# A change to a kernel

A Trainium2 kernel in raw Bass. Each change is traced through the code before it is run; then its result is given, and at the end why.

## The inputs

From the reference program:

~~~python
D_MODEL = 1024
BATCH = 1
SEQ = 256
DEPTH = 2
DEC_BATCH = 8
DEC_SEQ = 4
PAST_LEN = 2048
PAGE_SIZE = 128
CHUNK = 128
A_GROUPS = 8
A_GROUP_DIM = 128
D_A = A_GROUPS * A_GROUP_DIM
D_B = D_MODEL
CONV_W = 31
N_MEM = 256
M_HEADS = 4
M_HEAD_DIM = 256
D_M = M_HEADS * M_HEAD_DIM
PEER_HEADS = 8
PEER_KEY_DIM = 128
PEER_HALF = PEER_KEY_DIM // 2
N_KEYS = 128
N_EXPERTS = N_KEYS * N_KEYS
PEER_TOPK = 16
PEER_BLOCK = 256
EPS = 1e-6
SPLITS = [D_A, 2 * D_A, 2 * D_A + D_B, 2 * D_A + 2 * D_B, 2 * D_A + 2 * D_B + D_M,
          2 * D_A + 2 * D_B + D_M + D_MODEL, 2 * D_A + 2 * D_B + D_M + 2 * D_MODEL]
D_IN = 2 * D_A + 2 * D_B + D_M + 3 * D_MODEL
kernel_name = 'hybrid_sgu_conformer_peer_decoder_step'
_drawn_inputs = setup_inputs
def setup_inputs(seed: int = 0) -> dict:
    key = jax.random.key(seed)
    ks = iter(jax.random.split(key, 40))
    f32 = jnp.float32
    def nrm(shape, scale):
        return jax.random.normal(next(ks), shape, f32) * scale
    def gain(shape):
        return 1.0 + 0.05 * jax.random.normal(next(ks), shape, f32)
    return {
        'x_prompt': nrm((BATCH, SEQ, D_MODEL), 1.0),
        'x_sample': nrm((DEC_BATCH, DEC_SEQ, D_MODEL), 1.0),
        'mem_prompt': nrm((BATCH, N_MEM, D_MODEL), 1.0),
        'cache_mem_k': nrm((DEPTH, DEC_BATCH, N_MEM, M_HEADS, M_HEAD_DIM), 1.0),
        'cache_mem_v': nrm((DEPTH, DEC_BATCH, N_MEM, M_HEADS, M_HEAD_DIM), 1.0),
        'state_conv': nrm((DEPTH, DEC_BATCH, CONV_W - 1, D_B), 0.5),
        'norm_mix_g': gain((DEPTH, D_MODEL)),
        'w_in': nrm((DEPTH, D_MODEL, D_IN), D_MODEL ** -0.5),
        'a_ln_g': gain((DEPTH, D_A)),
        'a_ln_b': nrm((DEPTH, D_A), 0.02),
        'a_ws': nrm((DEPTH, A_GROUPS, CHUNK, CHUNK), 0.5 * CHUNK ** -0.5),
        'a_bs': gain((DEPTH, A_GROUPS, CHUNK)),
        'b_conv_w': nrm((DEPTH, CONV_W, D_B), CONV_W ** -0.5),
        'b_conv_b': nrm((DEPTH, D_B), 0.02),
        'b_ln_g': gain((DEPTH, D_B)),
        'b_ln_b': nrm((DEPTH, D_B), 0.02),
        'mem_norm_g': gain((DEPTH, D_MODEL)),
        'w_mem_k': nrm((DEPTH, D_MODEL, D_M), D_MODEL ** -0.5),
        'w_mem_v': nrm((DEPTH, D_MODEL, D_M), D_MODEL ** -0.5),
        'w_o_a': nrm((DEPTH, D_A, D_MODEL), D_A ** -0.5),
        'w_o_b': nrm((DEPTH, D_B, D_MODEL), D_B ** -0.5),
        'w_o_m': nrm((DEPTH, D_M, D_MODEL), D_M ** -0.5),
        'w_out': nrm((DEPTH, D_MODEL, D_MODEL), 0.5 * D_MODEL ** -0.5),
        'norm_ffn_g': gain((DEPTH, D_MODEL)),
        'peer_wq': nrm((DEPTH, D_MODEL, PEER_HEADS * PEER_KEY_DIM), D_MODEL ** -0.5),
        'peer_keys': nrm((DEPTH, PEER_HEADS, 2, N_KEYS, PEER_HALF), PEER_HALF ** -0.5),
        'peer_u': nrm((DEPTH, N_EXPERTS, D_MODEL), D_MODEL ** -0.5),
        'peer_v': nrm((DEPTH, N_EXPERTS, D_MODEL), (PEER_HEADS * PEER_TOPK) ** -0.5),
        'final_norm_g': gain((D_MODEL,)),
    }
def setup_inputs(seed=0):
    import zlib
    import numpy as np
    out = dict(_drawn_inputs(seed))
    spreads = {}
    factors = {'a_ln_b': 2.787,
     'a_bs': 4.172,
     'b_conv_b': 4.812,
     'b_ln_g': 3.731,
     'b_ln_b': 8.0,
     'norm_ffn_g': 3.812}
    for name, (base, spread) in spreads.items():
        noise = np.random.default_rng([zlib.crc32(name.encode()), seed]).standard_normal(out[name].shape)
        drawn = base * np.exp(spread * noise) if base else spread * noise
        out[name] = __import__('jax').numpy.asarray(drawn.astype(out[name].dtype))
    for name, factor in factors.items():
        out[name] = (out[name] * factor).astype(out[name].dtype)
    return out
~~~

## The kernel

This version passes the check below. Parts that the changes do not touch are left out, as marked.

~~~python
from contextlib import ExitStack
import numpy as np
import concourse.bass as bass
from concourse import mybir
F32 = mybir.dt.float32
U32 = mybir.dt.uint32
ALU = mybir.AluOpType
ACT = mybir.ActivationFunctionType
AX = mybir.AxisListType
P = 128
DEPTH = 2
D = 1024
KB = D // P
# ... lines 14 to 16 left out
CONV_W = 31
PAST = CONV_W - 1
M = 256
HEADS, HD = 4, 256
EPS = 1e-6
PH, NK, TOPK = 8, 128, 16
NEXP = NK * NK
NEG = -3.0e38
PORTIONS = 2 * DEPTH
COLS = (P, P + T_S)
TB = ((0,), (1, 2))
GROUPS = (4, 5)
STEPS = (8, 10)
FIRST = [sum(STEPS[i % 2] for i in range(m)) for m in range(PORTIONS + 1)]
NSTEP = FIRST[PORTIONS]
PAIRS = 8
SLOTS = 5
SCORE_SLOTS = 10
GROUP = []
# ... lines 36 to 59 left out
PER = dict(
# ... lines 61 to 68 left out
    conv=(1, 1), pe_csum=(1, 1), cd=(1, 1), csq=(1, 1), pe_csq=(1, 1), cvar=(1, 1), rt_c=(1, 1), cn=(1, 1), yb=(8, 8),
    pe_mg=(24, 0), pe_proj=(0, 24), gsig=(6, 24), mg=(6, 24), pe_mt=(2, 0), mt=(2, 0), pe_out=(4, 4), xo=(4, 4),
# ... lines 71 to 79 stand in the diff
               "ua": ("pe_ua", i + 1), "out": ("pe_out", i + 1), "wq": ("pe_wq", i + 1)}[kind]
    return name, at(name, m, k)
# ... lines 82 to 118 left out
PLACE = []
# ... lines 120 to 141 left out
    place = PLACE[m % 2]
# ... lines 143 to 153 left out
def build(nc, x_in, consts_in, mem_in, cache_in, state_in, w_in, small_in, vecs_in, fing_in, ws_in, wss_in,
          keys_in, uv_in, y_out, memk_out, memv_out, convp_out, convs_out, vn_out):
    with ExitStack() as ctx:
        def sb(name, shape, dt=F32):
            return ctx.enter_context(nc.sbuf_tensor(name, shape, dt))
        def sem(name):
            return ctx.enter_context(nc.semaphore(name))
        S = {name: sem("s_" + name) for name in tuple(PER) + RUN}
        w_landed = [sem(f"w_landed{i}") for i in range(RING)]
        uv_landed = [sem(f"uv_landed{i}") for i in range(SLOTS)]
# ... lines 164 to 169 stand in the diff
        k_stored, v_stored, k_landed, v_landed = sem("k_stored"), sem("v_stored"), sem("k_landed"), sem("v_landed")
        fing_landed, y_rows = sem("fing_landed"), sem("y_rows")
        spread_landed = sem("spread_landed")
        conv_stored, vn_stored, y_stored = sem("conv_stored"), sem("vn_stored"), sem("y_stored")
        sq_y, ms_y, rt_y, one_set = sem("sq_y"), sem("ms_y"), sem("rt_y"), sem("one_set")
        pe_last, u_landed = sem("pe_last"), sem("u_landed")
        uv_region = sb("uv", [P, 2 * SLOTS * 2 * D])
        uvbuf = [uv_region[:, 2 * D * i:2 * D * (i + 1)] for i in range(2 * SLOTS)]
        ring_region = sb("ring", [P, RING * 2 * D])
        ring = [ring_region[:, 2 * D * i:2 * D * (i + 1)] for i in range(RING)]
        kept_region = sb("kept", [P, len(KEPT) * 2 * D])
        kept = [kept_region[:, 2 * D * i:2 * D * (i + 1)] for i in range(len(KEPT))]
        keys_buf = sb("keys", [P, D])
        x = sb("x", [P, TILES, D])
        consts = sb("consts", [P, 2 * P + 32 + 16])
# ... lines 185 to 196 stand in the diff
        merged_flat = merged[:, :, :].rearrange("p c t -> p (c t)")
        prob = [merged_flat[:, M * i:M * (i + 1)] for i in range(2)]
        probT = [merged_flat[:, M * (2 + i):M * (3 + i)] for i in range(2)]
        osel = merged_flat[:, 4 * M:5 * M]
        merged_rows = merged_flat[:, 0:D]
# ... lines 202 to 226 left out
        pqT = phase[:, 0:KB * COLS[1]].rearrange("p (c t) -> p c t", c=KB)
        xnf_s = phase[0:T_S, KB * COLS[1]:KB * COLS[1] + D]
        fing = phase[:, 0:D]
        xnf_p = sb("xnf", [P, D])
        xnf = [xnf_p[:, :], xnf_s]
        scores = sb("scores", [P, SCORE_SLOTS, 256])
        pick = sb("pick", [P, 512 + 244])
        cand, rest, onehot = pick[:, 0:256], pick[:, 256:512], pick[:, 0:512]
# ... lines 235 to 238 left out
        top_v, top_if, cand_v, ab_f = cut(32), cut(32), cut(16), cut(32)
        pick_k = ab_f
        eid_f, gexp, gate, hid, gel = cut(16), cut(16), cut(32), cut(32), cut(32)
# ... lines 242 to 248 stand in the diff
        bnst = stat[:, 26:38]
        one, root_one = stat[:, 50:51], stat[:, 51:52]
# ... lines 251 to 256 left out
        ids = idx_u[:, 0:32]
        top_i = idx_u[:, 32:64]
        cand_i = idx_u[:, 64:80]
        ab_u = idx_u[:, 80:112]
        bank = [ctx.enter_context(nc.psum_tensor(f"bank{i}", [P, 512], F32)) for i in range(8)]
        vbank, turn, s_bank, t_bank = bank[0:2], bank[2:5], bank[5:7], bank[7]
        def score_bank(m, k):
            return (t_bank, turn[1] if m else vbank[1]) if k % 2 else s_bank
        block = ctx.enter_context(nc.Block())
        ROWS = (P, T_S)
        def landed(m, kind, i):
            if (m, kind, i) in EARLY:
                return early_landed[i], 16
            if (kind, i) in KEPT:
                return kept_landed[KEPT.index((kind, i))], 16 * (m // 2 + 1)
            if kind == "keys":
                return keys_landed, 16 * (m // 2 + 1)
            n = ITEM[m, kind, i]
            return w_landed[n % RING], 16 * (n // RING + 1)
        def dense(m, name):
            return turn[TURN[m % 2][name][0] % 3]
        def two(out, n):
            return out[:, :].rearrange("p (b c) -> p b c", b=2)[:, :, 0:n]
        def buf(m, kind, i):
            if (m, kind, i) in EARLY:
                return uvbuf[6 + i]
            if (kind, i) in KEPT:
                return kept[KEPT.index((kind, i))]
            return ring[ITEM[m, kind, i] % RING]
        @block.sync
        def _(sp):
            def load(m, kind, i):
# ... lines 289 to 291 left out
                if kind == "keys":
                    if m % 2 == 0:
                        if m:
                            sp.wait_ge(S["pe_sc"], at("pe_sc", m, 0))
                        sp.dma_start(keys_buf[:, :], keys_in[P * l:P * (l + 1), :]).then_inc(keys_landed, 16)
# ... lines 297 to 318 left out
            for m in range(PORTIONS):
                l, p = m // 2, m % 2
                rows_l = slice(P * l, P * (l + 1))
                if p == 0:
                    if m:
                        sp.wait_ge(S["yb"], at("yb", m, 0))
                        sp.wait_ge(S["pe_sgu"], at("pe_sgu", m, 0))
                        sp.wait_ge(S["pe_ffn"], at("pe_ffn", m, 0))
                    sp.dma_start(small[:, :], small_in[rows_l, :]).then_inc(small_landed, 16)
                    sp.dma_start(vecs[:, :], vecs_in[rows_l, :]).then_inc(small_landed, 16)
                for n, it in enumerate(items(m)):
# ... lines 330 to 339 left out
                    if p == 1 and n == 8:
                        sp.wait_ge(S["pe_xt"], at("pe_xt", m, 3))
                        sp.wait_ge(S["pe_sc"], at("pe_sc", m, 0))
# ... lines 343 to 356 left out
                        sp.dma_start(memv_out[rows_l, :], phase[:, 2 * D:4 * D]).then_inc(v_stored, 16)
                    if m == 0 and (kind, i) == ("mv", 0):
# ... lines 359 to 364 stand in the diff
                    if p == 0 and (kind, i) == ("out", 0):
                        sp.wait_ge(S["pe_sgu"], at("pe_sgu", m + 1, 0))
                        sp.dma_start(phase[:, 2 * D:4 * D], memv_out[rows_l, :]).then_inc(v_landed, 16)
                    if (kind, i) == (("mg", 2), ("ck", 5))[p]:
# ... lines 369 to 376 left out
            sp.wait_ge(S["pe_sc"], at("pe_sc", PORTIONS, 0))
# ... lines 378 to 392 left out
        @block.gpsimd
# ... lines 394 to 400 stand in the diff
                    pool.wait_ge(S["pe_glu"], at("pe_glu", 1, 4 * (t - 2)))
                if t >= SLOTS:
                    pool.wait_ge(S["v_used"], t - SLOTS + 1)
                if t == PAIRS * NSTEP - 1:
# ... lines 405 to 417 left out
            def mixing(m):
# ... lines 419 to 430 left out
                if p:
# ... lines 432 to 437 left out
                    nc.gpsimd.tensor_copy(seqz_own, yMA[:, :, P:P + T_S].rearrange("p b (n t) -> p n b t", n=NSEQ)).then_inc(S["qz"], 1)
# ... lines 439 to 459 left out
        def _(act):
            def A(out, in_, func, name, bias=0.0, scale=1.0, accum=None):
                ins = nc.scalar.activation(out, in_, func, bias=bias, scale=scale, **({} if accum is None else {"accum_out": accum}))
                return ins.then_inc(S[name], 1)
# ... lines 464 to 476 left out
            def mixing(m):
                l, p = m // 2, m % 2
                place, nt, tiles = PLACE[p], COLS[p], TB[p]
# ... lines 480 to 509 left out
                def weigh(h):
# ... lines 511 to 513 left out
                    A(prob[h % 2], s_bank[h % 2][:, 0:M], ACT.Exp, "pexp", bias=nmax[:, h % 2:h % 2 + 1], scale=HD ** -0.5,
                      accum=rsum[:, h % 2:h % 2 + 1])
# ... lines 516 to 538 left out
                def weigh_sample(j):
# ... lines 540 to 542 left out
                    A(prob[j], s_bank[j][:, 0:M], ACT.Exp, "pexp_s", bias=nmax[:, j:j + 1], scale=HD ** -0.5,
                      accum=rsum[:, j:j + 1])
# ... lines 545 to 657 left out
                if p == 0:
# ... lines 659 to 671 left out
                    for i in range(2):
                        yield place[f"mt{i}"]
                        act.wait_ge(S["pe_mt"], at("pe_mt", m, i + 1))
# ... lines 675 to 688 left out
                for i, t in enumerate(tiles):
                    r = ROWS[i]
                    act.wait_ge(S["xo"], at("xo", m, 4))
                    A(xnf[i], x[0:r, t], ACT.Square, "sq_f", accum=ssq[0:r, t:t + 1])
                for i, t in enumerate(tiles):
                    r = ROWS[i]
# ... lines 695 to 701 stand in the diff
                    act.wait_ge(S["pe_xt2"], at("pe_xt2", m, 3))
                    A(xnT[:, :, P:P + T_S], turn[2][:, 0:256].rearrange("p (k t) -> p k t", k=8), ACT.Copy, "xnt2")
                def score(k):
                    yield place[f"sc{k}"]
                    n = FIRST[m] + k
# ... lines 707 to 728 stand in the diff
                m, t, _, r0 = GROUP[gg]
                if i == 0:
                    act.wait_ge(S["xfrow"], at("xfrow", m + 1, 0))
                    if gg == 1:
                        act.wait_ge(S["pe_xt"], at("pe_xt", 1, 3))
                    if gg >= 2:
                        act.wait_ge(S["dots"], 2 * PAIRS * (gg - 1))
                ins = nc.scalar.activation(xrep[gg % 2][32 * i:32 * (i + 1), :], xnf[1 if t == 2 else 0][r0:r0 + 32], ACT.Copy)
                if i == 3:
# ... lines 738 to 744 stand in the diff
                act.wait_ge(S["scaled"], 2 * s + k // 4 + 1)
                if t >= 4:
# ... lines 747 to 752 left out
            def final(t, rows, groups):
                act.wait_ge(S["pe_sc"], at("pe_sc", PORTIONS, 0))
# ... lines 755 to 794 left out
        def _(dve):
# ... lines 796 to 810 left out
            def mixing(m):
                l, p = m // 2, m % 2
                place, nt, tiles = PLACE[p], COLS[p], TB[p]
# ... lines 814 to 993 left out
                            V.scalar_tensor_tensor(out=out, in0=gate_c, scalar=1.0, in1=own, op0=ALU.add, op1=ALU.mult).then_inc(S["mg"], 1)
# ... lines 995 to 997 left out
                            V.tensor_tensor(out, out, gate_c, ALU.add).then_inc(S["mg"], 1)
                def halves(row, n):
                    return row[:, 512 * n:512 * (n + 1)]
# ... lines 1001 to 1007 left out
                        V.scalar_tensor_tensor(out=out, in0=gate_j, scalar=1.0, in1=own, op0=ALU.add, op1=ALU.mult).then_inc(S["mg"], 1)
# ... lines 1009 to 1011 left out
                        V.tensor_tensor(out, out, gate_j, ALU.add).then_inc(S["mg"], 1)
# ... lines 1013 to 1061 left out
                def norm_c():
# ... lines 1063 to 1067 left out
                    dve.drain()
                    V.tensor_tensor(yB[:, :, 0:nt], yB[:, :, 0:nt], rb[:, 0:nt].unsqueeze(1).to_broadcast([P, KB, nt]), ALU.mult).then_inc(S["cn"], 1)
                if p == 0:
# ... lines 1071 to 1076 left out
                    if m == 0:
                        dve.drain()
# ... lines 1079 to 1103 left out
                for i in range(4):
                    yield place[f"out{i}"]
                    dve.wait_ge(S["pe_out"], at("pe_out", m, i + 1))
                    xs, got = x[:, p, 256 * i:256 * (i + 1)], dense(m, f"out{i}")
                    ins = V.scalar_tensor_tensor(out=xs, in0=got[:, 0:256], scalar=0.5, in1=xs, op0=ALU.mult, op1=ALU.add)
                    if p:
                        for g in range(4):
                            xs = x[0:T_S, 2, 256 * i + 64 * g:256 * i + 64 * (g + 1)]
# ... lines 1112 to 1122 stand in the diff
                    V.reciprocal(rstd[0:r, t:t + 1], rt[0:r, t:t + 1])
# ... lines 1124 to 1130 stand in the diff
            def top16(vals, idx, src, scratch):
                V.max(vals[:, 0:8], src)
                dve.drain()
                V.max_index(idx[:, 0:8], vals[:, 0:8], src)
                V.match_replace(scratch, vals[:, 0:8], src, NEG)
                dve.drain()
                V.max(vals[:, 8:16], scratch)
# ... lines 1138 to 1158 stand in the diff
                dve.drain()
                V.tensor_copy(ab_f, ab_u)
                dve.drain()
                oh3 = onehot.rearrange("p (k a) -> p k a", a=16)
                V.tensor_tensor(oh3, ab_f.unsqueeze(2).to_broadcast([P, 32, 16]),
                                iota16.unsqueeze(1).to_broadcast([P, 32, 16]), ALU.is_equal)
                dve.drain()
                for half in range(2):
                    part = oh3[:, 16 * half:16 * half + 16]
                    V.tensor_tensor(part, part, top_if[:, 16 * half:16 * half + 16].unsqueeze(1).to_broadcast([P, 16, 16]), ALU.mult)
                dve.drain()
                V.tensor_reduce(pick_k, oh3, AX.X, ALU.add)
                dve.drain()
                V.scalar_tensor_tensor(out=eid_f, in0=pick_k[:, 0:16], scalar=float(NK), in1=pick_k[:, 16:32], op0=ALU.mult, op1=ALU.add)
                dve.drain()
                if s == NSTEP - 1:
                    for half in range(2):
                        V.tensor_scalar(ids_last[:, 2 * half:2 * half + 2], eid_f[:, 14:16], 2.0, float(2 * NEXP * l + half), ALU.mult, ALU.add)
                V.tensor_scalar(ids[:, 16 * (s % 2):16 * (s % 2) + 16], eid_f, float(NEXP * l), None, ALU.add).then_inc(S["ids"], 1)
            def gates(s):
                dve.wait_ge(S["gexp"], s + 1)
                V.reciprocal(grec, gsum)
                dve.drain()
                V.tensor_scalar(gate[:, 16 * (s % 2):16 * (s % 2) + 16], gexp, grec, None, ALU.mult)
                dve.drain()
# ... lines 1184 to 1204 left out
            def add_group(gg):
                m, t, _, r0 = GROUP[gg]
                dve.wait_ge(S["v_used"], 2 * PAIRS * (gg + 1))
                for i in range(2):
                    if i:
                        dve.drain()
# ... lines 1211 to 1214 left out
            def final(t, rows, j):
                dve.wait_ge(sq_y, j + 1)
                V.tensor_scalar(msq[rows, t:t + 1], ssq[rows, t:t + 1], 1.0 / D, EPS, ALU.mult, ALU.add).then_inc(ms_y, 1)
                dve.wait_ge(rt_y, j + 1)
                V.reciprocal(rstd[rows, t:t + 1], rt[rows, t:t + 1])
                dve.drain()
                dve.wait_ge(fing_landed, 16)
                for n in range(2):
                    cols = slice(512 * n, 512 * (n + 1))
# ... lines 1224 to 1226 left out
            def last_rows():
                for q in range(4):
                    rows, cols = slice(32 * q, 32 * (q + 1)), slice(256 * q, 256 * (q + 1))
# ... lines 1230 to 1232 left out
                dve.drain()
            def last_norm():
                gg = len(GROUP) - 1
                dve.wait_ge(S["v_used"], 2 * PAIRS * (gg + 1))
                V.tensor_tensor(x_last, x_last, vbank[gg % 2][:, 0:256], ALU.add).then_inc(S["xadd"], 1)
                dve.wait_ge(pe_last, 1)
                V.tensor_scalar(msq_last, s_bank[0][:, 0:1], 1.0 / D, EPS, ALU.mult, ALU.add).then_inc(ms_y, 1)
                dve.wait_ge(rt_y, 4)
                V.reciprocal(rstd_last, rt_last)
                dve.drain()
                V.scalar_tensor_tensor(out=y_last, in0=x_last, scalar=rstd_last, in1=fing_last, op0=ALU.mult, op1=ALU.mult).then_inc(y_rows, 1)
            def layer(s):
                return next(i for i in range(PORTIONS) if s < FIRST[i + 1]) // 2
            V.memset(one, 1.0).then_inc(one_set, 1)
            dve.wait_ge(consts_landed, 16)
# ... lines 1248 to 1255 stand in the diff
            pick_half(1, 1)
            gates(0)
            scale_fold(0, 0)
            scale_fold(0, 1)
            for m in range(PORTIONS):
                mix = first if m == 0 else stepper(mixing(m + 1)) if m + 1 < PORTIONS else None
                for u in range(PAIRS * STEPS[m % 2]):
                    t = PAIRS * FIRST[m] + u
# ... lines 1264 to 1270 stand in the diff
                        gates(s + 1)
                    elif k == 5 and s + 1 < NSTEP:
                        scale_fold(s + 1, 0)
                    elif k == 6 and s + 2 < NSTEP:
# ... lines 1275 to 1294 left out
        def _(pe):
            MM = nc.tensor.matmul
            def weights(m, kind, i):
                pe.wait_ge(*landed(m, kind, i))
                return buf(m, kind, i).rearrange("p (k c) -> p k c", k=KB)
            def down(out, w, b, rhs):
                for k in range(KB):
                    ins = MM(out, w[:, k, P * b:P * (b + 1)], rhs(k), start=k == 0, stop=k == KB - 1)
                return ins
# ... lines 1304 to 1312 left out
            def transposes(rows, rows_s, name, m, ready):
                p = m % 2
                for i in range(2):
                    pe.wait_ge(S[ready], at(ready, m, 1 + i if ready == "xfrow" else 1))
                    for k in range(4):
                        ins = nc.tensor.transpose(turn[i][:, P * k:P * (k + 1)], rows[:, P * (4 * i + k):P * (4 * i + k + 1)], ident)
                    ins.then_inc(S[name], 1)
                if p:
                    pe.wait_ge(S[ready], at(ready, m, PER[ready][1]))
                    for k in range(KB):
                        ins = nc.tensor.transpose(turn[2][:, T_S * k:T_S * (k + 1)], rows_s[:, P * k:P * (k + 1)], ident[0:T_S, 0:T_S])
                    ins.then_inc(S[name], 1)
            def mixing(m):
                l, p = m // 2, m % 2
                place, nt, tiles = PLACE[p], COLS[p], TB[p]
                def tokens(k):
                    return xnT[:, k, 0:nt]
# ... lines 1330 to 1340 left out
                def bank_for(name):
                    if TURN[p][name][1]:
                        of, k = emptied(m, name)
                        pe.wait_ge(S[of], k)
                    return dense(m, name)
# ... lines 1346 to 1537 left out
                def spread(rows, name):
                    for n in range(2):
                        for g in range(4):
                            k = rows.start + 4 * n + g
                            ins = MM(s_bank[n][:, P * g:P * (g + 1)], ident[rows, k:k + 1].to_broadcast([KB, P]), vecs[rows, :],
                                     start=True, stop=True)
                    ins.then_inc(S[name], 1)
# ... lines 1545 to 1587 left out
                def sum_squares():
                    yield place["csq"]
                    if m == 0:
                        pe.wait_ge(S["cred"], 2)
                        ins = MM(t_bank[:, 0:nt], ones, rb[:, 0:nt], start=True, stop=True)
                    else:
                        pe.wait_ge(S["csq"], at("csq", m, 1))
# ... lines 1595 to 1600 stand in the diff
                    pe.wait_ge(S["o"], at("o", m, 4))
                    own_chunk(0, yMA)
# ... lines 1603 to 1627 left out
                    pe.wait_ge(S["yb"], at("yb", m, 8))
# ... lines 1629 to 1641 stand in the diff
                    yield place["ot"]
                    pe.wait_ge(S["osel"], at("osel", m, 1))
# ... lines 1644 to 1681 left out
                    gate(17)
                    pe.wait_ge(S["yb"], at("yb", m, 8))
# ... lines 1684 to 1690 stand in the diff
                        if i == 0:
                            pe.wait_ge(S["mg"], at("mg", m, 24))
                        across(out[:, 0:256], lambda k: merged[:, k, 0:P], w)
                        ins = across_sample(out, lambda k: merged[:, k, P:nt], w)
                    else:
                        for k in range(KB):
                            if i == 0 and k % 4 == 0:
# ... lines 1698 to 1708 stand in the diff
                        pe.wait_ge(*landed(m, "keys", 0))
# ... lines 1710 to 1725 stand in the diff
                    if i == 3:
                        pe.wait_ge(S["pq"], at("pq", m, 1))
                    w = weights(m, "wq", i)
                    for b in range(2):
                        ins = down(turn[i % 3][:, 256 * b:256 * b + nt], w, b, tokens)
                    ins.then_inc(S["pe_wq"], 1)
                    if i == 1:
                        yield from score(0)
                if m == 0:
                    pe.wait_ge(S["pq"], at("pq", m, 4))
# ... lines 1736 to 1771 left out
            MM(s_bank[0][:, 0:1], fold_last, ssq_last, start=True, stop=True).then_inc(pe_last, 1)
def kernel(**inputs):
    import concourse.bacc as bacc
    from concourse.bass_utils import run_bass_kernel_spmd
    I = {k: np.asarray(v) for k, v in inputs.items()}
    L = DEPTH
    def cols(w):
        return w.reshape(KB, P, -1).transpose(1, 0, 2)
# ... lines 1780 to 1789 left out
    for l in range(L):
        w = cols(I["w_in"][l])
        part = [w[:, :, D * i:D * (i + 1)] for i in range(8)]
        def blocks(a, b):
            return [np.concatenate([a[:, :, P * c:P * (c + 1)], b[:, :, P * c:P * (c + 1)]], axis=2) for c in range(KB)]
        def quarters(a):
            return [a[:, :, 256 * i:256 * (i + 1)] for i in range(4)]
        tiles = blocks(part[3], part[2])
# ... lines 1798 to 1801 left out
        for i, (g, name) in enumerate(((part[7], "w_o_m"), (part[5], "w_o_a"), (part[6], "w_o_b"))):
            for first, a in ((GATE, g), (OWN, cols(I[name][l]))):
                for n in range(2):
# ... lines 1805 to 1817 stand in the diff
    ws = I["a_ws"].transpose(0, 3, 1, 2)
# ... lines 1819 to 1825 stand in the diff
        "vecs_in": vecs.reshape(L * P, P), "fing_in": fing, "ws_in": ws.reshape(L * P, -1),
        "wss_in": wss.reshape(L * T_S, -1), "keys_in": keys.reshape(L * P, -1),
        "uv_in": np.concatenate([I["peer_u"], I["peer_v"]], axis=2).reshape(-1, 2 * D),
# ... lines 1829 to 1847 left out
    return tuple(np.ascontiguousarray(a) for a in (y_prompt, y_sample, mk, mvv, cp, cs, vn))
~~~

## The check

Each version is built for the chip and then run in the instruction-level simulator with its race detector on. The run must end, and the outputs must be finite and agree with the reference within bounds. A version can fail by a data race, a semaphore race, a deadlock, NaN or inf, wrong values, a read of memory that it has not written, or a refusal by the build. The simulator fills memory that was never written with NaN and refuses most reads of bytes that still belong to an earlier tile.

## Change 1, to the kernel above

~~~diff
--- before.py
+++ after.py
@@ -71,9 +71,10 @@
     memred=(1, 0), cred=(2, 0), pe_ffn=(1, 1), sq_f=(1, 2), ms_f=(1, 2), rt_f=(1, 2), xfrow=(2, 3), pe_xt2=(2, 3), xnt2=(2, 3),
     pe_wq=(4, 4), pq=(4, 4), pe_sc=STEPS, score=STEPS,
 )
+PER_0 = dict(pe_ffn=0, pe_xt2=4, xnt2=4)
 RUN = ("ids", "cmax", "gexp", "scaled", "dots", "gel", "diag", "v_used", "xrep", "xadd")
 def at(name, m, k):
-    return sum(PER[name][i % 2] for i in range(m)) + k
+    return sum(PER_0.get(name, PER[name][0]) if i == 0 else PER[name][i % 2] for i in range(m)) + k
 def freed(m, kind, i):
     name, k = {"glu": ("pe_glu", 2 * i + 2), "mk": ("pe_mk", i + 1), "mv": ("pe_mv", i + 1), "q": ("pe_q", i + 1),
                "ck": ("pe_sk", i + 1), "va": ("pe_va", i + 1), "cv": ("pe_so", i + 1), "mg": (("pe_mg", "pe_proj")[m % 2], i + 1),
@@ -164,6 +165,8 @@
         x_landed = [sem(f"x_landed{t}") for t in range(TILES)]
         early_landed = [sem(f"early_landed{i}") for i in range(len(EARLY))]
         kept_landed = [sem(f"kept_landed{i}") for i in range(len(KEPT))]
+        row_landed, half_scored, half_out = sem("row_landed"), sem("half_scored"), sem("half_out")
+        ids_first, pe_rms, rms_out = sem("ids_first"), sem("pe_rms"), sem("rms_out")
         keys_landed = sem("keys_landed")
         consts_landed, small_landed = sem("consts_landed"), sem("small_landed")
         mem_landed, state_landed, ws_landed = sem("mem_landed"), sem("state_landed"), sem("ws_landed")
@@ -185,12 +188,13 @@
         ident, ones = consts[:, 0:P], consts[:, P:2 * P]
         fold = consts[:, 2 * P:2 * P + 32]
         iota16 = consts[:, 2 * P + 32:2 * P + 48]
-        small = sb("small", [P, KB * CONV_W + 5 * KB])
+        small = sb("small", [P, KB * CONV_W + 6 * KB])
         wconv = small[:, 0:KB * CONV_W].rearrange("p (c w) -> p c w", c=KB)
-        g_mix, g_mem, conv_b, bln_g, bln_b = (small[:, KB * (CONV_W + i):KB * (CONV_W + i + 1)] for i in range(5))
+        g_mix, g_mem, conv_b, bln_g, bln_b, g_ffn = (small[:, KB * (CONV_W + i):KB * (CONV_W + i + 1)] for i in range(6))
         vecs = sb("vecs", [P, P])
         BS, LN_G, LN_B, FFN_G = (slice(32 * i, 32 * i + KB) for i in range(4))
         ln_rows = [uvbuf[i][:, 0:D] for i in range(2)]
+        ffn_row = uvbuf[2][:, 0:D]
         def feature(name):
             return sb(name, [P, KB, COLS[1]])
         xnT, yMA, yB, merged = feature("xnT"), feature("yMA"), feature("yB"), feature("merged")
@@ -242,7 +246,9 @@
         gsum, grec, ncmax = cut(1), cut(1), cut(1)
         diag = sb("diag", [P, 4, 2, 32])
         gated_fold = sb("gated_fold", [P, 2 * PAIRS, 32])
+        cand2 = gated_fold[:, 0:PAIRS].rearrange("p c t -> p (c t)")
         stat = sb("stat", [P, 60])
+        rms_step = stat[:, 56:60]
         ssq, msq, rt, rstd = (stat[:, 3 * i:3 * i + 3] for i in range(4))
         rsum, rmax, nmax, rinv = (stat[:, 12 + 2 * i:14 + 2 * i] for i in range(4))
         mv = stat[:, 20:26].rearrange("p (t c) -> p t c", t=3)
@@ -359,6 +365,7 @@
                         for i, rows in enumerate((LN_G, LN_B)):
                             sp.dma_start(ln_rows[i], vecs_in[rows, :].rearrange("k c -> (k c)").unsqueeze(0).to_broadcast([P, D])).then_inc(
                                 spread_landed, 16)
+                        sp.dma_start(ffn_row, vecs_in[FFN_G, :].rearrange("k c -> (k c)").unsqueeze(0).to_broadcast([P, D])).then_inc(row_landed, 16)
                         for _, _, c in EARLY:
                             r = WROW["glu", c]
                             sp.dma_start(uvbuf[6 + c], w_in[P * r:P * (r + 1), :]).then_inc(early_landed[c], 16)
@@ -394,7 +401,10 @@
         def _(pool):
             def gather(t):
                 s, k, b = t // PAIRS, t % PAIRS, t % SLOTS
-                pool.wait_ge(S["ids"], s + 1)
+                if t < PAIRS // 2:
+                    pool.wait_ge(ids_first, 1)
+                else:
+                    pool.wait_ge(S["ids"], s + 1)
                 if t == 2:
                     pool.wait_ge(S["pe_xt"], at("pe_xt", 1, 3))
                 if t in (3, 4):
@@ -695,7 +705,7 @@
                     act.wait_ge(S["ms_f"], at("ms_f", m, i + 1))
                     A(rt[0:r, t:t + 1], msq[0:r, t:t + 1], ACT.Sqrt, "rt_f")
                 yield place["tr2"]
-                for i in range(2):
+                for i in range(2 if m else 0):
                     act.wait_ge(S["pe_xt2"], at("pe_xt2", m, i + 1))
                     A(xnT[:, 4 * i:4 * i + 4, 0:P], turn[i][:, :].rearrange("p (k t) -> p k t", k=4), ACT.Copy, "xnt2")
                 if p:
@@ -707,22 +717,25 @@
                     act.wait_ge(S["pe_sc"], at("pe_sc", m, k + 1))
                     if n >= SCORE_SLOTS:
                         act.wait_ge(S["cmax"], n - SCORE_SLOTS + 1)
-                    for b in range(2):
+                    for b in (0, 1) if n else (1,):
                         ins = nc.scalar.activation(scores[:, n % SCORE_SLOTS, NK * b:NK * (b + 1)], score_bank(m, k)[b][:, 0:NK], ACT.Copy)
                     ins.then_inc(S["score"], 1)
                 for i in range(4):
                     yield place[f"wq{i}"]
-                    if m == 0 and i == 0:
-                        repeat_rows(0, 0)
-                        repeat_rows(0, 1)
                     act.wait_ge(S["pe_wq"], at("pe_wq", m, i + 1))
                     A(pqT[:, 2 * i:2 * i + 2, 0:nt], two(turn[i % 3], nt), ACT.Copy, "pq")
                     if m == 0 and i == 0:
-                        repeat_rows(0, 2)
+                        act.wait_ge(half_scored, 1)
+                        nc.scalar.activation(scores[:, 0, 0:NK], score_bank(0, 0)[0][:, 0:NK], ACT.Copy).then_inc(half_out, 1)
                     if i == 1:
                         yield from score(0)
                     if m == 0 and i == 1:
-                        repeat_rows(0, 3)
+                        act.wait_ge(pe_rms, 1)
+                        nc.scalar.activation(rms_step, vbank[0][:, 0:4], ACT.Copy).then_inc(rms_out, 1)
+                        repeat_rows(0, 0)
+                        repeat_rows(0, 1)
+                    if m == 0 and i >= 2:
+                        repeat_rows(0, i)
                 for k in range(1, STEPS[p]):
                     yield from score(k)
             def repeat_rows(gg, i):
@@ -738,7 +751,7 @@
                     ins.then_inc(S["xrep"], 1)
             def gate_exp(s):
                 act.wait_ge(S["cmax"], s + 1)
-                A(gexp, cand_v, ACT.Exp, "gexp", bias=ncmax, accum=gsum)
+                A(gexp, cand_v, ACT.Exp, "gexp", bias=ncmax, scale=1.0 if s >= FIRST[1] else rms_step[:, s // 2:s // 2 + 1], accum=gsum)
             def diags(t):
                 s, k = t // PAIRS, t % PAIRS
                 act.wait_ge(S["gel"], t + 1)
@@ -1112,11 +1125,18 @@
                             ins = V.scalar_tensor_tensor(out=xs, in0=got[32 * g:32 * (g + 1), 256:320], scalar=0.5, in1=xs,
                                                          op0=ALU.mult, op1=ALU.add)
                     ins.then_inc(S["xo"], 1)
+                    for n in {2: (0, 1), 3: (2, 3)}.get(i, ()) if m == 0 else ():
+                        dve.wait_ge(S["pe_xt2"], n + 1)
+                        V.tensor_tensor(xnT[:, 2 * n:2 * n + 2, 0:P], vbank[n // 2][:, 256 * (n % 2):256 * (n % 2) + 256].rearrange("p (k t) -> p k t", k=2),
+                                        g_ffn[:, 2 * n:2 * n + 2].unsqueeze(2).to_broadcast([P, 2, P]), ALU.mult).then_inc(S["xnt2"], 1)
                 for i, t in enumerate(tiles):
                     r = ROWS[i]
                     dve.wait_ge(S["sq_f"], at("sq_f", m, i + 1))
                     V.tensor_scalar(msq[0:r, t:t + 1], ssq[0:r, t:t + 1], 1.0 / D, EPS, ALU.mult, ALU.add).then_inc(S["ms_f"], 1)
-                dve.wait_ge(S["pe_ffn"], at("pe_ffn", m, 1))
+                if m:
+                    dve.wait_ge(S["pe_ffn"], at("pe_ffn", m, 1))
+                else:
+                    dve.wait_ge(row_landed, 16)
                 for i, t in enumerate(tiles):
                     r = ROWS[i]
                     dve.wait_ge(S["rt_f"], at("rt_f", m, i + 1))
@@ -1124,7 +1144,7 @@
                     dve.drain()
                     for n in range(2):
                         ins = V.scalar_tensor_tensor(out=halves(xnf[i], n), in0=halves(x[0:r, t], n), scalar=rstd[0:r, t:t + 1],
-                                                     in1=s_bank[n][0:r, :], op0=ALU.mult, op1=ALU.mult)
+                                                     in1=s_bank[n][0:r, :] if m else halves(ffn_row, n), op0=ALU.mult, op1=ALU.mult)
                         if i == 0 or n == 1:
                             ins.then_inc(S["xfrow"], 1)
                 yield place["end"]
@@ -1138,21 +1158,70 @@
                 dve.drain()
                 V.max_index(idx[:, 8:16], vals[:, 8:16], scratch)
             def pick_half(s, half):
-                if half == 0:
+                if s == 0 and half == 0:
+                    dve.wait_ge(half_out, 1)
+                elif s == 0 or half == 0:
                     m = next(i for i in range(PORTIONS) if s < FIRST[i + 1])
                     dve.wait_ge(S["score"], at("score", m, s - FIRST[m] + 1))
                     dve.drain()
                 top16(top_v[:, 16 * half:16 * half + 16], top_i[:, 16 * half:16 * half + 16],
                       scores[:, s % SCORE_SLOTS, NK * half:NK * (half + 1)], rest[:, NK * half:NK * (half + 1)])
-            def pick_pairs():
+            def sum_pairs():
                 dve.drain()
                 V.tensor_tensor(cand.rearrange("p (a b) -> p a b", a=16), top_v[:, 0:16].unsqueeze(2).to_broadcast([P, 16, 16]),
                                 top_v[:, 16:32].unsqueeze(1).to_broadcast([P, 16, 16]), ALU.add)
                 V.tensor_copy(top_if, top_i)
                 dve.drain()
+            def shift(s):
+                if s >= FIRST[1]:
+                    V.tensor_scalar(ncmax, cand_v[:, 0:1], -1.0, None, ALU.mult).then_inc(S["cmax"], 1)
+                    return
+                if s == 0:
+                    dve.wait_ge(rms_out, 1)
+                V.tensor_scalar(ncmax, cand_v[:, 0:1], rms_step[:, s // 2:s // 2 + 1], -1.0, ALU.mult, ALU.mult).then_inc(S["cmax"], 1)
+            def pick_pairs(s):
+                sum_pairs()
                 top16(cand_v, cand_i, cand, rest)
                 dve.drain()
-                V.tensor_scalar(ncmax, cand_v[:, 0:1], -1.0, None, ALU.mult).then_inc(S["cmax"], 1)
+                shift(s)
+            def experts(s, l, a, b):
+                n = b - a
+                V.tensor_scalar(ab_u[:, a:b], cand_i[:, a:b], 4, None, ALU.logical_shift_right)
+                V.tensor_scalar(ab_u[:, 16 + a:16 + b], cand_i[:, a:b], 15, None, ALU.bitwise_and)
+                dve.drain()
+                pick2, ab2 = (v.rearrange("p (h k) -> p h k", h=2)[:, :, a:b] for v in (ab_f, ab_u))
+                V.tensor_copy(pick2, ab2)
+                dve.drain()
+                oh = onehot.rearrange("p (h k a) -> p h k a", h=2, a=16)
+                for half in range(2):
+                    c = 16 * half
+                    V.tensor_tensor(oh[:, half, a:b], ab_f[:, c + a:c + b].unsqueeze(2).to_broadcast([P, n, 16]),
+                                    iota16.unsqueeze(1).to_broadcast([P, n, 16]), ALU.is_equal)
+                dve.drain()
+                for half in range(2):
+                    part = oh[:, half, a:b]
+                    V.tensor_tensor(part, part, top_if[:, 16 * half:16 * half + 16].unsqueeze(1).to_broadcast([P, n, 16]), ALU.mult)
+                dve.drain()
+                for half in range(2):
+                    V.tensor_reduce(pick_k[:, 16 * half + a:16 * half + b], oh[:, half, a:b], AX.X, ALU.add)
+                dve.drain()
+                V.scalar_tensor_tensor(out=eid_f[:, a:b], in0=pick_k[:, a:b], scalar=float(NK), in1=pick_k[:, 16 + a:16 + b], op0=ALU.mult, op1=ALU.add)
+                dve.drain()
+                return V.tensor_scalar(ids[:, 16 * (s % 2) + a:16 * (s % 2) + b], eid_f[:, a:b], float(NEXP * l), None, ALU.add)
+            def pick_first():
+                sum_pairs()
+                V.max(cand_v[:, 0:8], cand)
+                dve.drain()
+                V.max_index(cand_i[:, 0:8], cand_v[:, 0:8], cand)
+                V.match_replace(cand2, cand_v[:, 0:8], cand, NEG)
+                dve.drain()
+                experts(0, 0, 0, 8).then_inc(ids_first, 1)
+                V.max(cand_v[:, 8:16], cand2)
+                dve.drain()
+                V.max_index(cand_i[:, 8:16], cand_v[:, 8:16], cand2)
+                dve.drain()
+                experts(0, 0, 8, 16).then_inc(S["ids"], 1)
+                shift(0)
             def pick_experts(s, l):
                 V.tensor_scalar(ab_u[:, 0:16], cand_i, 4, None, ALU.logical_shift_right)
                 V.tensor_scalar(ab_u[:, 16:32], cand_i, 15, None, ALU.bitwise_and)
@@ -1248,8 +1317,7 @@
             stepper(mixing(0))(1e9)
             pick_half(0, 0)
             pick_half(0, 1)
-            pick_pairs()
-            pick_experts(0, 0)
+            pick_first()
             first = stepper(mixing(1))
             first(PLACE[1]["tr"])
             pick_half(1, 0)
@@ -1264,7 +1332,7 @@
                     s, k = t // PAIRS, t % PAIRS
                     dots(t)
                     if k == 0 and s + 1 < NSTEP:
-                        pick_pairs()
+                        pick_pairs(s + 1)
                     elif k == 1 and s + 1 < NSTEP:
                         pick_experts(s + 1, layer(s + 1))
                     elif k == 3 and s + 1 < NSTEP:
@@ -1595,6 +1663,71 @@
                         for k in range(KB):
                             ins = MM(t_bank[:, 0:nt], ones, csq[p][:, k, 0:nt], start=k == 0, stop=k == KB - 1)
                     ins.then_inc(S["pe_csq"], 1)
+                def merge_turn(i):
+                    out = bank_for(f"mt{i}")
+                    pe.wait_ge(S["mg"], at("mg", m, 5 + i))
+                    for k in range(4):
+                        ins = nc.tensor.transpose(out[:, P * k:P * (k + 1)], merged_rows[:, P * (4 * i + k):P * (4 * i + k + 1)], ident)
+                    ins.then_inc(S["pe_mt"], 1)
+                def first_out(i, r):
+                    out, w = dense(0, f"out{i}"), buf(0, "out", i).rearrange("p (k c) -> p k c", k=KB)
+                    pe.wait_ge(S["mt"], 1 + r)
+                    for k in range(4 * r, 4 * r + 4):
+                        ins = MM(out[:, 0:256], yMA[:, k, 0:P], w[:, k, :], start=k == 0, stop=k == KB - 1)
+                    return ins
+                def turn_quarter(i):
+                    pe.wait_ge(S["xo"], i + 1)
+                    for k in (2 * i, 2 * i + 1):
+                        ins = nc.tensor.transpose(vbank[k // 4][:, P * (k % 4):P * (k % 4 + 1)], x[:, 0, P * k:P * (k + 1)], ident)
+                    ins.then_inc(S["pe_xt2"], 1)
+                def first_tail():
+                    merge_turn(0)
+                    for i in range(2):
+                        pe.wait_ge(*landed(0, "out", i))
+                        bank_for(f"out{i}")
+                        first_out(i, 0)
+                    merge_turn(1)
+                    for i in range(2):
+                        first_out(i, 1).then_inc(S["pe_out"], 1)
+                    for i in (2, 3):
+                        w, out = weights(0, "out", i), bank_for(f"out{i}")
+                        for k in range(KB):
+                            ins = MM(out[:, 0:256], yMA[:, k, 0:P], w[:, k, :], start=k == 0, stop=k == KB - 1)
+                        ins.then_inc(S["pe_out"], 1)
+                        if i == 2:
+                            turn_quarter(0)
+                            turn_quarter(1)
+                    turn_quarter(2)
+                    w = weights(0, "wq", 0)
+                    for k in range(KB):
+                        if k == 3:
+                            turn_quarter(3)
+                        if k % 2 == 0:
+                            pe.wait_ge(S["xnt2"], k // 2 + 1)
+                        MM(turn[0][:, 0:P], w[:, k, 0:P], tokens(k), start=k == 0, stop=k == KB - 1)
+                    down(turn[0][:, 256:256 + P], w, 1, tokens).then_inc(S["pe_wq"], 1)
+                    w = weights(0, "wq", 1)
+                    down(turn[1][:, 0:P], w, 0, tokens)
+                    pe.wait_ge(*landed(0, "keys", 0))
+                    pe.wait_ge(S["pq"], 1)
+                    half_score(0, 0, 0).then_inc(half_scored, 1)
+                    down(turn[1][:, 256:256 + P], w, 1, tokens).then_inc(S["pe_wq"], 1)
+                    pe.wait_ge(S["pq"], 2)
+                    half_score(0, 0, 1).then_inc(S["pe_sc"], 1)
+                    pe.wait_ge(S["xfrow"], 1)
+                    for j in range(4):
+                        ins = MM(vbank[0][:, j:j + 1], ident[:, 32 * j:32 * (j + 1)].unsqueeze(1).to_broadcast([P, 4, 32]),
+                                 rstd[:, 0:1], start=True, stop=True)
+                    ins.then_inc(pe_rms, 1)
+                def half_score(m, k, b):
+                    keys = keys_buf[:, :].rearrange("p (h b n) -> p h b n", h=PH // 2, b=2)
+                    a = GROUP[(FIRST[m] + k) // 2][2]
+                    for i in range(4):
+                        h = 4 * (k % 2) + i
+                        part = slice(64 * (h % 2), 64 * (h % 2 + 1))
+                        ins = MM(score_bank(m, k)[b][32 * i:32 * (i + 1), 0:NK], pqT[part, 4 * (k % 2) + 2 * b + i // 2, a:a + 32],
+                                 keys[part, h // 2, b], start=True, stop=True)
+                    return ins
                 if p == 0:
                     yield from gate_chunk(0)
                     yield place["pr0"]
@@ -1629,13 +1762,9 @@
                     own_chunk(4, yB)
                     yield place["pr5"]
                     own_chunk(5, yB)
-                    for i in range(2):
+                    for i in range(2 if m else 0):
                         yield place[f"mt{i}"]
-                        out = bank_for(f"mt{i}")
-                        pe.wait_ge(S["mg"], at("mg", m, 5 + i))
-                        for k in range(4):
-                            ins = nc.tensor.transpose(out[:, P * k:P * (k + 1)], merged_rows[:, P * (4 * i + k):P * (4 * i + k + 1)], ident)
-                        ins.then_inc(S["pe_mt"], 1)
+                        merge_turn(i)
                 else:
                     yield place["mg0"]
                     gate(0)
@@ -1684,7 +1813,10 @@
                     project(16, yB)
                     project(17, yB)
                     yield from gated(18, 24, yB)
-                for i in range(4):
+                if m == 0:
+                    yield place["out0"]
+                    first_tail()
+                for i in range(4 if m else 0):
                     yield place[f"out{i}"]
                     w, out = weights(m, "out", i), bank_for(f"out{i}")
                     if p:
@@ -1698,11 +1830,12 @@
                                 pe.wait_ge(S["mt"], at("mt", m, 1 + k // 4))
                             ins = MM(out[:, 0:256], yMA[:, k, 0:P], w[:, k, :], start=k == 0, stop=k == KB - 1)
                     ins.then_inc(S["pe_out"], 1)
-                yield place["ffn"]
-                spread(FFN_G, "pe_ffn")
-                yield place["tr2"]
-                pe.wait_ge(S["xo"], at("xo", m, 4))
-                transposes(xnf[0], xnf[1], "pe_xt2", m, "xfrow")
+                if m:
+                    yield place["ffn"]
+                    spread(FFN_G, "pe_ffn")
+                    yield place["tr2"]
+                    pe.wait_ge(S["xo"], at("xo", m, 4))
+                    transposes(xnf[0], xnf[1], "pe_xt2", m, "xfrow")
                 def score(k):
                     yield place[f"sc{k}"]
                     if k == 0:
@@ -1710,16 +1843,9 @@
                     pe.wait_ge(S["pq"], at("pq", m, 2 if k == 0 else 4))
                     if k >= 2:
                         pe.wait_ge(S["score"], at("score", m, k - 1))
-                    keys = keys_buf[:, :].rearrange("p (h n) -> p h n", h=PH)
-                    a = GROUP[(FIRST[m] + k) // 2][2]
-                    for i in range(4):
-                        h = 4 * (k % 2) + i
-                        for b in range(2):
-                            part = slice(64 * b, 64 * (b + 1))
-                            ins = MM(score_bank(m, k)[b][32 * i:32 * (i + 1), 0:NK], pqT[part, h, a:a + 32], keys[part, h],
-                                     start=True, stop=True)
-                    ins.then_inc(S["pe_sc"], 1)
-                for i in range(4):
+                    half_score(m, k, 0)
+                    half_score(m, k, 1).then_inc(S["pe_sc"], 1)
+                for i in range(0 if m else 2, 4):
                     yield place[f"wq{i}"]
                     if i == 0:
                         pe.wait_ge(S["xnt2"], at("xnt2", m, 2 + p))
@@ -1805,13 +1931,14 @@
                     for r in range(2):
                         wide[first[2 * i + n] + r] = a[:, 4 * r:4 * r + 4, 512 * n:512 * (n + 1)].reshape(P, KB, 256)
         tiles += [wide[i] for i in range(24)]
-        tiles += quarters(cols(I["w_out"][l])) + quarters(cols(I["peer_wq"][l]))
+        halves = I["peer_wq"][l].reshape(D, 2, PH // 2, 2, 64).transpose(0, 1, 3, 2, 4).reshape(D, D)
+        tiles += quarters(cols(I["w_out"][l])) + quarters(cols(halves))
         wl.append(np.stack(tiles))
     wall = np.stack(wl)
     def chan(a):
         return a.reshape(L, KB, P).transpose(0, 2, 1)
     wc = I["b_conv_w"].reshape(L, CONV_W, KB, P).transpose(0, 3, 2, 1).reshape(L, P, -1)
-    small = np.concatenate([wc] + [chan(I[n]) for n in ("norm_mix_g", "mem_norm_g", "b_conv_b", "b_ln_g", "b_ln_b")], axis=2)
+    small = np.concatenate([wc] + [chan(I[n]) for n in ("norm_mix_g", "mem_norm_g", "b_conv_b", "b_ln_g", "b_ln_b", "norm_ffn_g")], axis=2)
     vecs = np.stack([I["a_bs"], *(I[n].reshape(L, KB, P) for n in ("a_ln_g", "a_ln_b", "norm_ffn_g"))], axis=1)
     vecs = np.concatenate([vecs, np.zeros((L, 4, 32 - KB, P), vecs.dtype)], axis=2)
     fing = np.broadcast_to(I["final_norm_g"][None], (P, D))
@@ -1819,7 +1946,7 @@
     wss = np.zeros((L, NSEQ, DSEQ, KB, NSEQ, DSEQ), ws.dtype)
     for n in range(NSEQ):
         wss[:, n, :, :, n, :] = ws[:, :DSEQ, :, :DSEQ]
-    keys = I["peer_keys"].transpose(0, 2, 4, 1, 3)
+    keys = I["peer_keys"].reshape(L, PH // 2, 2, 2, NK, 64).transpose(0, 2, 5, 1, 3, 4)
     arrays = {
         "x_in": x_rows.reshape(P, TILES, D), "consts_in": consts, "mem_in": memT, "cache_in": cache.reshape(-1, 2 * D),
         "state_in": state.reshape(L * P, -1), "w_in": wall.reshape(L * NW * P, -1), "small_in": small.reshape(L * P, -1),
~~~

### Trace

1. The hunks in order.
   - `PER_0`/`at`: portion 0 counts `pe_ffn` 0, `pe_xt2` 4, `xnt2` 4.
   - New semaphores: `row_landed`, `half_scored`, `half_out`, `ids_first`, `pe_rms`, `rms_out`.
   - `small` gains 8 columns (`g_ffn`). `ffn_row` is `uvbuf[2]`, `cand2` lies in `gated_fold`, `rms_step` is `stat[:, 56:60]`.
   - sync: one more broadcast load. gpsimd: gathers 0..3 wait `ids_first`.
   - scalar: no portion-0 `xnt2` copies, a split first score copy, the `rms_step` copy, moved `repeat_rows`, a scaled `gexp`.
   - vector: portion-0 `xnT` from `vbank`, `ffn_row` in place of `s_bank`, `pick_first`, `shift`, `experts`.
   - tensor: `first_tail`, `turn_quarter`, `half_score`, the `pe_rms` matmuls.
   - host: `peer_wq` and `peer_keys` reordered, `norm_ffn_g` added.

2. Counts. `turn_quarter` runs for 0..3, so `pe_xt2` gets 4. The vector loop runs n=0,1 after i=2 and n=2,3 after i=3, so `xnt2` gets 4. Portion 1 waits `at("pe_xt2", 1, 1)` = 5 and `at("xnt2", 1, 3)` = 7, matching three further increments. `at("pe_ffn", 2, 0)` = 0+1 = 1, and portion 1 still spreads once. The scalar engine's later `xnt2` increments need `pe_xt2` ≥ 5, which PE gives only after its portion-0 waits up to 4. The counts agree.

3. Can `first_tail` deadlock? PE gives `pe_out` 3, then quarters 0 and 1 wait `xo` 1 and 2. Vector produces `xo` 3 after `pe_out` 3 and then waits `pe_xt2` 1 and 2, both already issued without needing `xo` 3. PE's out3 raises `pe_out` to 4; quarter 2 waits `xo` 3. In wq0, k=0 needs `xnt2` 1, k=2 needs 2, and k=3 runs quarter 3 after `xo` 4. k=4 and k=6 need `xnt2` 3 and 4, which follow `pe_xt2` 3 and 4. No cycle appears.

4. Which banks do the quarters share? `vbank[k // 4]` puts k=0..3 (quarters 0, 1) in `vbank[0]` and k=4..7 (quarters 2, 3) in `vbank[1]`. Vector reads `vbank[n // 2][:, 256 * (n % 2):...]` after `pe_xt2` ≥ n+1, so it reads half a bank once that half alone is done.
   - n=0 is released by quarter 0. Quarter 1 waits only `xo` ≥ 2, given earlier, and writes columns 256:512 of `vbank[0]`. Nothing orders that write against the n=0 read.
   - n=2 needs `pe_xt2` ≥ 3, given by quarter 2 before wq0. Vector reaches it directly after the instruction that makes `xo` 4. PE stands at k=3 in `pe.wait_ge(S["xo"], 4)`: its k=2 wait needed only `xnt2` ≥ 2, given before `xo` 4. The same increment therefore releases PE's write of `vbank[1]` columns 256:512 and leaves vector free to read columns 0:256 of that bank.

5. Does disjointness of columns close this? No: both accesses cover all 128 partitions. The Trainium skill's PSUM page says a TensorE write and a VectorE read on one bank and quadrant at once raise a collision, disjoint columns included, and that the hardware does not arbitrate. The wait that would order them is the other half's `pe_xt2` count, 2 for n=0 and 4 for n=2; the code waits 1 and 3. For n=1 and n=3 the counts 2 and 4 do cover the whole bank. The conflict for n=2 is the stronger one, since both sides start from the same event.

6. Is the half-score path similarly exposed? `half_score(0,0,0)` writes `s_bank[0]`, which scalar reads after `half_scored`. PE next writes `turn[1]` and then `s_bank[1]`. Scalar's read of `turn[1]` waits `pe_wq` 2, after both of its halves. The banks are separate here.

7. Layout. Query feature = 512·(k%2) + 256·b + 64·i + d, so block 4(k%2)+2b+i//2 and partitions 64(i%2). `half_score` indexes exactly that. Key rows 64·(h%2)+d and columns (h//2, b, n) match. `pq` 1 covers blocks 0,1 (b=0) and `pq` 2 covers blocks 2,3 (b=1). One bank now takes matmuls from row tiles 0 and 64 on different quadrants. The PSUM page quotes a vendor rule against different row tiles in one bank at once, while its measured errors are for one bank and quadrant. This remains a lesser risk.

8. Scaling. `pe_rms` forms out[p, j] = rstd[32j + p%32], after `xfrow` 1; portion 0 has 8 steps over 4 groups, so `s // 2` picks the group. Positive scaling keeps the ranking, and `shift` gives -max·rstd. `vbank[0]` is free there, since PE has waited `xnt2` 4. `shift(0)` waits `rms_out`; scalar reaches that copy after `pe_sc` 1, which needs only `pq` 2. The values hold.

9. `pick_first`. `onehot` overlays `cand`, but `match_replace` has moved the remainder to `cand2` and a drain follows. `experts(0,0,0,8)` fills id columns 0:8 for gathers 0..3; gather 4 waits `ids` 1. Each dependent pair is drained. `scale_fold(0, …)` reuses `gated_fold` later on the same engine.

10. `ffn_row`: vector waits `row_landed` 16. Gather 1 waits `ids_first`, issued after the last portion-0 read. Other users of `uvbuf[2]`, the bank number of out3 (wq0 starts in `turn[0]` before `xo` 4) and earlier users of `vbank` lie in left-out lines, so nothing is concluded from them.

11. Weighing: counts, deadlock, layout and numbers hold on the printed lines. The surviving fault is the half-bank read in portion 0: vector's n=0 and n=2 reads of `vbank` are unordered with PE's next transposes into the same bank, and n=2 should overlap on practically every schedule. The likely failure is a data race reported as a PSUM bank conflict. The remaining doubt is whether the detector works by bank or only by bytes.

Verdict before the run: it fails with a data race (chance of passing: 40 in 100).

### Result

The version was refused by the build.

~~~text
AssertionError: matmul: the stationary operand (lhsT) lowers to [[304, 128], [0, 4], [1, 32]], which must be a [K, M] pattern with exactly one free dimension (got 3 dims including the partition dim); slice or rearrange lhsT so its free dims merge (the compiler back end: "RHS AP can only have one free dimension")
  line 1888, in _: stepper(mixing(0))(1e9)
  line 153, in upto: head[0] = next(work, None)
  line 1818, in mixing: first_tail()
  line 1719, in first_tail: ins = MM(vbank[0][:, j:j + 1], ident[:, 32 * j:32 * (j + 1)].unsqueeze(1).to_broadcast([P, 4, 32]),
~~~

## Trying a fix

The build refuses the stationary operand of the `pe_rms` matmul in `first_tail`. `ident[:, 32 * j:32 * (j + 1)].unsqueeze(1).to_broadcast([P, 4, 32])` lowers to [[304, 128], [0, 4], [1, 32]]: 128 partitions at the 304-column row of `consts`, then a repeat of 4 with step 0, then 32 columns with step 1. A step of 0 cannot merge with a run of 32, so two free dimensions remain where one is allowed. The change added this line. A repair has to put `rstd` of partition 32j + p%32 into output partition p with a stationary operand whose free dimensions merge into one. Four matmuls per `j` do this, each with the plain 32-column slice and its own 32 output partitions, as `half_score` already places its outputs. The other printed stationary operands have one free dimension.

~~~diff
--- before.py
+++ after.py
@@ -1717,6 +1717,7 @@
                     pe.wait_ge(S["xfrow"], 1)
                     for j in range(4):
-                        ins = MM(vbank[0][:, j:j + 1], ident[:, 32 * j:32 * (j + 1)].unsqueeze(1).to_broadcast([P, 4, 32]),
-                                 rstd[:, 0:1], start=True, stop=True)
+                        for i in range(4):
+                            ins = MM(vbank[0][32 * i:32 * (i + 1), j:j + 1], ident[:, 32 * j:32 * (j + 1)],
+                                     rstd[:, 0:1], start=True, stop=True)
                     ins.then_inc(pe_rms, 1)
                 def half_score(m, k, b):
~~~

Each stationary operand is now a [128, 32] slice, and the sixteen outputs fill the same 128 by 4 block. A start flag clears written-bits, not data, so earlier columns stay. `pe_rms` still rises once, on the last matmul. The refusal hid the run itself: the half-bank reads of step 4, the mixed row tiles of step 7 and the bank of `out3`, which rests on a left-out line, remain possible faults. The odds are a little above even. Chance of passing: 60 in 100.

The patched version failed with a data race.

~~~text
PsumBankConflict: PSUM bank conflict (core 0): DVE READ(bank0) and the earlier PE WRITE(bank0) both use PSUM bank 0, partitions 0-31, and nothing orders them: the earlier instruction is PE instruction #607 and engine DVE is only synchronized with PE instructions through #605. Two engines may not access one 2048-byte PSUM bank within the same 32-partition quadrant at the same time, reads included and whether or not their bytes overlap (here partitions 0-127 on PE and 0-127 on DVE): the bank is one single-ported RAM per partition and the hardware does not arbitrate. On trn2 the NEFF runs to completion and NRT reports TRAINIUM_NC_ERROR_TYPE_PSUM_COLLISION (NRT_EXEC_COMPLETED_WITH_ERR, code 1004), a colliding read can return corrupted data and a colliding Activation or DVE write is mostly dropped; measured for every pairing of a PE write, an Activation read or write and a DVE read or write in one block, clean across quadrants and across banks. Order the two with a semaphore wait, or put them on different banks. (neuron-cc's scheduler fences such pairs, in a pass concourse does not run; T
~~~

### A second try, on top of the first

The first fault is gone: the kernel builds, and a fault that the refusal hid now shows, the one found by steps 4 and 5. The message, cut at its end, names a vector read of bank 0, which is `vbank[0]`, and PE instruction #607, with vector synchronized only through #605. Each `turn_quarter` makes two transposes, so #605 most likely ends quarter 0 and #607 quarter 1. `dve.wait_ge(S["pe_xt2"], n + 1)` releases the n=0 read at count 1, while quarter 1 writes the other half of the bank. The n=2 read at count 3 has the same slip in `vbank[1]` against quarter 3. Each read has to wait for both quarters of its bank: 2 for n=0 and 1, 4 for n=2 and 3. Changing this one wait keeps the banks and the early transposes.

~~~diff
--- before.py
+++ after.py
@@ -1127,5 +1127,5 @@
                     ins.then_inc(S["xo"], 1)
                     for n in {2: (0, 1), 3: (2, 3)}.get(i, ()) if m == 0 else ():
-                        dve.wait_ge(S["pe_xt2"], n + 1)
+                        dve.wait_ge(S["pe_xt2"], 2 * (n // 2) + 2)
                         V.tensor_tensor(xnT[:, 2 * n:2 * n + 2, 0:P], vbank[n // 2][:, 256 * (n % 2):256 * (n % 2) + 256].rearrange("p (k t) -> p k t", k=2),
                                         g_ffn[:, 2 * n:2 * n + 2].unsqueeze(2).to_broadcast([P, 2, P]), ALU.mult).then_inc(S["xnt2"], 1)
~~~

Counts 2 and 4 cover every transpose into the bank read. No cycle arises: quarter 1 needs `xo` 2, given before the n=0 wait, and quarter 3 needs `xo` 4 and, through k=2, `xnt2` 2, both given before the n=2 wait. The `pe_rms` write into `vbank[0]` still follows `xnt2` 4. The bank of `out3` against wq0's early write of `turn[0]` and the earlier users of the shared buffers rest on left-out lines; passing is more likely than not. Chance of passing: 72 in 100.

The patched version passed the check.

The check passes, so in the simulator the two waits order the half-bank reads; the patched version was not run on a chip. Both patches cure their faults. Given up is the overlap of the n=0 and n=2 reads with the next quarter's transposes into the same bank. Only the bank 0 conflict was reported, so no run proves the n=2 count alone. The worry about `out3`, a guess at a left-out line, did not show. The mixed row tiles of step 7 raised no error either; what a chip does with them was not tried.

## Why change 1 failed

The deciding rule for the refusal comes from the build: a stationary operand has one free dimension. `spread` keeps it, repeating a single column. For the second fault, the Trainium skill's page "PSUM — Partial Sum Buffer" forbids two engines on one bank and quadrant at once, even at disjoint columns. Before the change `transposes` filled `turn[0]` or `turn[1]` whole before its `pe_xt2` increment, so no reader met a half-filled bank.

On a chip. The build refuses this version, so no program exists and nothing reaches a chip.

The trace in hindsight. Step 8 went wrong. It wrote "`pe_rms` forms out[p, j] = rstd[32j + p%32]" and checked the value, the free bank and the order of waits, but assumed that the operand could be encoded. Setting its step and count pairs beside `spread`'s single step-0 dimension would have shown the second free dimension.

Steps 4 and 5 named a real fault that the refusal hid. The first try's run reported the conflict in bank 0, the n=0 pair; step 5 held the n=2 pair to be the stronger one, which that run does not settle. Step 11 ranked this race first, although a refusal by the build comes before any schedule.

To carry over. When a change gives a matmul a new stationary operand, above all one that is broadcast or rearranged, write out its step and count pairs and check that the free dimensions merge into one, before tracing banks and semaphores.
